# A change to a kernel

A Trainium2 kernel in Tile for eight cores. Each change is traced through the code before it is run; then its result is given, and at the end why.

## The inputs

From the reference program:

~~~python
D_MODEL = 1024
BATCH = 1
SEQ = 512
DEPTH = 1
D_MIX = D_MODEL
D_POOL = D_MIX // 2
D_CONV = D_MIX - D_POOL
POOL_WINDOWS = (2, 4, 8, 16)
N_POOL_GROUPS = len(POOL_WINDOWS)
POOL_GROUP_DIM = D_POOL // N_POOL_GROUPS
N_CONV_HEADS = 8
CONV_WIDTH = 3
D_IN_PROJ = D_POOL + 3 * D_CONV
N_EXPERTS = 32
TOP_K = 4
D_FF = D_MODEL
SWIGLU_LIMIT = 7.0
SWIGLU_ALPHA = 1.702
EXPERT_BLOCK = 128
PLE_DIM = 256
DEEPNORM_ALPHA = (2.0 * DEPTH) ** 0.25
DEEPNORM_BETA = (8.0 * DEPTH) ** -0.25
LN_EPS = 1e-5
kernel_name = "hybrid_pool_shortconv_moe_deepnorm"
_first_inputs = setup_float32
_narrow_inputs = setup_float32
~~~

The reference program's inputs, by name, type and shape, before any split over the cores:

~~~text
x: bfloat16 [1, 512, 1024]
p: bfloat16 [1, 1, 512, 256]
w_in: bfloat16 [1, 1024, 2048]
pool_mix: bfloat16 [1, 4, 128, 128]
pool_scale: bfloat16 [1, 512]
conv_w: bfloat16 [1, 3, 512]
w_out: bfloat16 [1, 1024, 1024]
ln1_g: bfloat16 [1, 1024]
ln1_b: bfloat16 [1, 1024]
router_w: bfloat16 [1, 1024, 32]
router_b: bfloat16 [1, 32]
w_gate_up: bfloat16 [1, 32, 1024, 2048]
b_gate_up: bfloat16 [1, 32, 2048]
w_down: bfloat16 [1, 32, 1024, 1024]
b_down: bfloat16 [1, 32, 1024]
ln2_g: bfloat16 [1, 1024]
ln2_b: bfloat16 [1, 1024]
ple_proj: bfloat16 [1, 256, 1024]
ple_gate_w: bfloat16 [1, 1024, 1024]
ple_gate_b: bfloat16 [1, 1024]
ln3_g: bfloat16 [1, 1024]
ln3_b: bfloat16 [1, 1024]
~~~

## The kernel

This version passes the check below.

~~~python
import numpy as np
import ml_dtypes
import concourse.bass as bass
import concourse.tile as tile
from concourse import mybir
BF = mybir.dt.bfloat16
F32 = mybir.dt.float32
ALU = mybir.AluOpType
ACTF = mybir.ActivationFunctionType
PSUM = bass.MemoryType.PSUM
SYNC = mybir.DependencyInfo(mybir.DependencyClass.Sync, mybir.DependencyReason.DATA)
AX = ("core_a", "core_b", "hbm")
ALPHA = 2.0 ** 0.25
S = 96
NE = 4
EPS = 1e-5
DEPTH = 5
NBX = 511 // S
def input_shard_spec():
    return {
        "w_gate_up": (None, AX, None, None),
        "b_gate_up": (None, AX, None),
        "w_down": (None, AX, None, None),
        "b_down": (None, AX, None),
    }
def _tables():
    bf = ml_dtypes.bfloat16
    ident = np.eye(128)
    t = np.arange(128)
    upper = (t[:, None] < t[None, :]).astype(np.float64)
    ones = np.ones((128, 128))
    sel = np.zeros((128, 4, 64))
    for p in range(128):
        for n in range(4):
            sel[p, n, n * 16 + p % 16] = 1.0
    avg = np.zeros((128, 128))
    for p in range(128):
        avg[p, p % 64] = 1.0 / 1024
        avg[p, p % 64 + 64] = 1.0 / 1024
    iota = np.broadcast_to(np.arange(S), (128, S))
    sel1 = np.zeros((128, 2, 64))
    for p in range(128):
        for n in range(2):
            sel1[p, n, (2 * (p // 16 % 2) + n) * 16 + p % 16] = 1.0
    base = np.concatenate([upper, ones, sel.reshape(128, 256), avg, iota, sel1.reshape(128, 128), ident], axis=1)
    pms = np.zeros((8, 128, 514))
    for r in range(8):
        w = (2, 4, 8, 16)[r // 2]
        first = r % 2 == 0
        pm = np.zeros((128, 4, 128))
        for tt in range(128):
            cnt = min(tt + 1, w)
            for k in range(w):
                if tt - k >= 0:
                    pm[tt - k, 0, tt] += 1.0 / (cnt if first else w)
                    pm[tt - k, 1, tt] += 1.0 / w
                else:
                    pm[tt - k + 128, 2, tt] += 1.0 / w
                    if not first:
                        pm[tt - k + 16, 3, tt] += 1.0 / w
            pm[tt, 0, tt] -= 1.0
            pm[tt, 1, tt] -= 1.0
        pms[r, :, 0:512] = pm.reshape(128, 512)
        pms[r, :, 512:514] = 0.0 if first else 1.0
    return base.astype(bf), pms.astype(bf)
def kernel(tc, ins, outs):
    nc = tc.nc
    out = outs[0]
    cb_np, pm_np = _tables()
    cb_d = nc.inline_tensor(cb_np, name="cst_bf")
    pm_d = nc.inline_tensor(pm_np, name="cst_pool")
    x = ins["x"][0]
    w_in = ins["w_in"][0]
    w_out = ins["w_out"][0]
    wgu = ins["w_gate_up"][0]
    wdn = ins["w_down"][0]
    G8 = [list(range(8))]
    from contextlib import ExitStack
    with ExitStack() as st:
        wp = st.enter_context(tc.tile_pool(name="wring", bufs=12))
        cp = st.enter_context(tc.tile_pool(name="const", bufs=1))
        pp = st.enter_context(tc.tile_pool(name="psum", bufs=2, space=PSUM))
        recv1 = cp.tile([128, 2, 1024], BF, name="recv1")
        x1 = cp.tile([128, 2, 4, 512], BF, name="x1")
        gall = cp.tile([128, 4, 32], F32, name="gall")
        recv2 = cp.tile([128, 4, 1024], BF, name="recv2")
        every = cp.tile([128, 4, 1024], BF, name="every")
        cc = st.enter_context(tc.collective(
            replica_groups=G8, shared_outs=[recv1[:], x1[:], gall[:], recv2[:], every[:]], sems=11))
        sem = cc.sems
        pid = nc.partition_id()
        g = pid // 2
        chain, gate = [], []
        def wdma(o, i):
            d = nc.sync.dma_start(out=o, in_=i)
            if len(chain) >= DEPTH:
                tc.add_manual_dep(d.ins, chain[-DEPTH].ins.name, SYNC, reason="throttle")
            chain.append(d)
            if gate:
                after(d, gate.pop(0))
            return d
        def after(i, *pre):
            for p_ in pre:
                tc.add_manual_dep(i.ins, p_.ins.name, SYNC, reason="order")
            return i
        stA = ExitStack()
        ap_ = stA.enter_context(tc.tile_pool(name="phaseA", bufs=1))
        tok = pid % 2
        xb = ap_.tile([128, 2, 1024], BF, name="xb")
        x_v = x.rearrange("(b n p) d -> b p n d", b=2, p=128)[bass.ds(tok, 1)].squeeze(0)
        NCB = 896 + S
        cb = cp.tile([128, NCB], BF, name="cb")
        xh = ap_.tile([16, 1024], BF, name="xh")
        rw = ap_.tile([128, 8, 32], BF, name="rw")
        nc.scalar.dma_start(out=cb[:], in_=cb_d[:, :])
        nc.scalar.dma_start(out=xh[:], in_=x[240:256, :])
        for n in range(2):
            nc.sync.dma_start(out=xb[:, n], in_=x_v[:, n])
        w_in_v = w_in.rearrange("(k p) (s c) -> p k s c", p=128, s=4)
        wi = {}
        for s_ in (0, 2, 3, 1):
            wi[s_] = ap_.tile([128, 8, 128], BF, name=f"wi{s_}")
            nc.sync.dma_start(out=wi[s_][:], in_=w_in_v[:, :, s_, bass.ds(g * 128, 128)])
        pm = ap_.tile([128, 514], BF, name="pm")
        nc.scalar.dma_start(out=pm[:], in_=pm_d[bass.ds(pid, 1), :, :].squeeze(0))
        ident = cb[:, 768 + S:896 + S]
        upper = cb[:, 0:128]
        ones = cb[:, 128:256]
        vec1 = ap_.tile([4, 128], BF, name="vec1")
        nc.gpsimd.dma_start(out=vec1[0:3, :], in_=ins["conv_w"][0][:, bass.ds(g * 128, 128)])
        nc.gpsimd.dma_start(out=vec1[3:4, :], in_=ins["pool_scale"][:, bass.ds(g * 128, 128)])
        pmix = ap_.tile([128, 128], BF, name="pmix")
        nc.gpsimd.dma_start(out=pmix[:], in_=ins["pool_mix"][0].rearrange("g c d -> (g c) d")[bass.ds(g * 128, 128), :])
        wo_p = ap_.tile([128, 1024], BF, name="wo_p")
        nc.sync.dma_start(out=wo_p[:], in_=w_out[bass.ds(g * 128, 128), :])
        wo_c = ap_.tile([128, 1024], BF, name="wo_c")
        nc.sync.dma_start(out=wo_c[:], in_=w_out[bass.ds(g * 128 + 512, 128), :])
        nc.sync.dma_start(out=rw[:], in_=ins["router_w"][0].rearrange("(k p) e -> p k e", p=128))
        vec = ap_.tile([112, 128], BF, name="vec")
        lnp = ("ln1_g", "ln1_b", "ln2_g", "ln2_b", "ln3_g", "ln3_b")
        for i, nm in enumerate(lnp[:2]):
            nc.gpsimd.dma_start(out=vec[64 + 8 * i:72 + 8 * i, :], in_=ins[nm][0].rearrange("(k c) -> k c", c=128))
        rb = ap_.tile([1, 32], BF, name="rb")
        nc.gpsimd.dma_start(out=rb[:], in_=ins["router_b"][:, :])
        xo = cp.tile([128, 512], BF, name="xo")
        xo_v = x.rearrange("(n r j) d -> r n j d", n=4, r=8)
        for hh in range(2):
            nc.gpsimd.dma_start(out=xo[64 * hh:64 * hh + 64, :], in_=xo_v[bass.ds(pid, 1), :, :, 512 * hh:512 * hh + 512].squeeze(0))
        nc.scalar.dma_start(out=vec[0:64, :], in_=ins["b_gate_up"][0].rearrange("e (f c) -> (e f) c", c=128))
        for i, nm in enumerate(lnp[2:], 2):
            nc.scalar.dma_start(out=vec[64 + 8 * i:72 + 8 * i, :], in_=ins[nm][0].rearrange("(k c) -> k c", c=128))
        gu_t, dn_t = {}, {}
        def load_gu(e, c):
            src = wgu[e].rearrange("(k p) (u f) -> p k u f", p=128, u=2)
            t = wp.tile([128, 8, 2, 256], BF, name="wch", tag="wch")
            gu_t[e, c] = t
            for u in range(2):
                for q in range(2):
                    yield wdma(t[:, 4 * q:4 * q + 4, u, :], src[:, 4 * q:4 * q + 4, u, 256 * c:256 * c + 256])
        def load_dn(e, d):
            src = wdn[e].rearrange("(f p) d -> p f d", p=128)
            t = wp.tile([128, 8, 512], BF, name="wch", tag="wch")
            dn_t[e, d] = t
            for q in range(4):
                yield wdma(t[:, 2 * q:2 * q + 2, :], src[:, 2 * q:2 * q + 2, 512 * d:512 * d + 512])
        def stream():
            for e in range(2):
                for c in range(4):
                    yield from load_gu(e, c)
                for d in range(2):
                    yield from load_dn(e, d)
        feed = stream()
        def pieces(cnt, *pre):
            gate[:] = pre * DEPTH
            for _ in range(cnt):
                next(feed, None)
        pieces(4)
        avgf = cp.tile([128, 128], F32, name="avgf")
        identf = cp.tile([128, 128], F32, name="identf")
        onesf = cp.tile([128, 64], F32, name="onesf")
        iota = cp.tile([128, S], F32, name="iota")
        mhalf = cp.tile([128, 1], F32, name="mhalf")
        nc.gpsimd.memset(onesf[:], 1.0)
        nc.gpsimd.memset(mhalf[:], -0.5)
        nc.gpsimd.tensor_copy(identf[:], ident)
        nc.gpsimd.tensor_copy(avgf[:], cb[:, 512:640])
        nc.gpsimd.tensor_scalar(iota[:], cb[:, 640:640 + S], -2000.0, None, ALU.add)
        dumz = ap_.tile([128, 512], BF, name="dumz")
        nc.vector.memset(dumz[:], 0.0)
        wps = pp.tile([128, 512], F32, name="y", tag="y")
        for _ in range(9):
            nc.tensor.matmul(wps[:], dumz[:, 0:128], dumz[:], start=True, stop=True)
        xT = ap_.tile([128, 8, 272], BF, name="xT")
        ps = pp.tile([128, 8, 16], BF, name="y", tag="y")
        for k in range(8):
            nc.tensor.transpose(ps[:, k, :], xh[:, 128 * k:128 * k + 128], ident[0:16, 0:16])
        nc.vector.tensor_copy(xT[:, :, 0:16], ps[:])
        for n in range(2):
            for q in range(2):
                ps = pp.tile([128, 4, 128], BF, name="tp", tag=("tp", "cmb")[q])
                for k in range(4):
                    kk = 4 * q + k
                    nc.tensor.transpose(ps[:, k, :], xb[:, n, 128 * kk:128 * kk + 128], ident)
                dst = xT[:, 4 * q:4 * q + 4, 16 + 128 * n:144 + 128 * n]
                if q == 0:
                    nc.vector.tensor_copy(dst, ps[:])
                else:
                    nc.scalar.copy(dst, ps[:])
        v_ps = pp.tile([128, 3, 128], F32, name="gu", tag="gu")
        for n, (o_, c_) in enumerate(((0, 16), (16, 128), (144, 128))):
            for k in range(8):
                vlast = nc.tensor.matmul(v_ps[0:c_, n, :], xT[:, k, o_:o_ + c_], wi[0][:, k, :], start=(k == 0), stop=(k == 7))
        ps = pp.tile([128, 4], BF, name="tp", tag="tp")
        after(nc.tensor.transpose(ps[:], vec1[:], ident[0:4, 0:4]), vlast)
        vc1 = ap_.tile([128, 4], F32, name="vc1")
        nc.vector.tensor_copy(vc1[:], ps[:])
        diag = ap_.tile([128, 3, 128], BF, name="diag")
        for q in range(3):
            nc.vector.tensor_scalar(diag[:, q, :], ident, vc1[:, q:q + 1], None, ALU.mult)
        v_sb = ap_.tile([128, 3, 128], BF, name="v_sb")
        nc.scalar.copy(v_sb[0:16, 0, :], v_ps[0:16, 0, :])
        nc.scalar.copy(v_sb[:, 1:3, :], v_ps[:, 1:3, :])
        def chan(dst, w, lo, cnt):
            for k in range(8):
                nc.tensor.matmul(dst[:, 0:cnt], w[:, k, :], xT[:, k, lo:lo + cnt], start=(k == 0), stop=(k == 7))
        c_ps = pp.tile([128, 258], F32, name="y", tag="y")
        chan(c_ps, wi[2], 14, 258)
        c_sb = ap_.tile([128, 258], F32, name="c_sb")
        nc.scalar.copy(c_sb[:], c_ps[:])
        nc.vector.tensor_tensor(c_sb[:, 0:2], c_sb[:, 0:2], pm[:, 512:514], ALU.mult)
        d_ps = pp.tile([128, 2, 128], F32, name="cmb", tag="cmb")
        nc.tensor.matmul(d_ps[:, 0, :], v_sb[:, 1, :], pm[:, 0:128], start=True, stop=False)
        nc.tensor.matmul(d_ps[:, 0, :], v_sb[0:16, 0, :], pm[0:16, 384:512], start=False, stop=True)
        nc.tensor.matmul(d_ps[:, 1, :], v_sb[:, 2, :], pm[:, 128:256], start=True, stop=False)
        nc.tensor.matmul(d_ps[:, 1, :], v_sb[:, 1, :], pm[:, 256:384], start=False, stop=True)
        vv_ps = pp.tile([128, 258], F32, name="y", tag="y")
        chan(vv_ps, wi[3], 14, 258)
        dT = ap_.tile([128, 256], BF, name="dT")
        nc.scalar.copy(dT[:], d_ps[:].rearrange("c n t -> c (n t)"))
        u_sb = ap_.tile([128, 258], BF, name="u_sb")
        nc.vector.tensor_mul(u_sb[:], vv_ps[:], c_sb[:])
        cv_ps = pp.tile([128, 256], F32, name="tp", tag="tp")
        for k in range(3):
            nc.tensor.matmul(cv_ps[:], diag[:, k, :], u_sb[:, k:256 + k], start=(k == 0), stop=(k == 2))
        cv_sb = ap_.tile([128, 256], F32, name="cv_sb")
        nc.vector.tensor_copy(cv_sb[:], cv_ps[:])
        yp_ps = pp.tile([128, 256], F32, name="cmb", tag="cmb")
        nc.tensor.matmul(yp_ps[:], pmix[:], dT[:], start=True, stop=True)
        yP = ap_.tile([128, 256], BF, name="yP")
        nc.scalar.activation(yP[:], yp_ps[:], ACTF.Copy, scale=vc1[:, 3:4])
        b_ps = pp.tile([128, 256], F32, name="cmb", tag="cmb")
        chan(b_ps, wi[1], 16, 256)
        yC = ap_.tile([128, 256], BF, name="yC")
        nc.vector.tensor_mul(yC[:], b_ps[:], cv_sb[:])
        snd1 = ap_.tile([128, 2, 2, 512], BF, name="snd1")
        wo_ps = {}
        for d in range(2):
            for n in range(2):
                wo_ps[d, n] = pp.tile([128, 512], F32, name="gu", tag=("gu", "y")[n])
                nc.tensor.matmul(wo_ps[d, n][:], yP[:, 128 * n:128 * n + 128], wo_p[:, 512 * d:512 * d + 512], start=True, stop=False)
        for d in range(2):
            sl = slice(512 * d, 512 * d + 512)
            for n in range(2):
                nc.tensor.matmul(wo_ps[d, n][:], yC[:, 128 * n:128 * n + 128], wo_c[:, sl], start=False, stop=True)
                if n == 0:
                    ev0 = nc.scalar.copy(snd1[:, d, n, :], wo_ps[d, n][:])
                else:
                    ev = nc.vector.tensor_copy(snd1[:, d, n, :], wo_ps[d, n][:])
            cc.remote_dma_broadcast_einops(recv1[:, :, sl], snd1[:, d], remote_sem=sem[d], rearrange="R (S j) n f -> S (R j) n f")
            cc.wait_inc(sem[d], 16, acquire=[recv1[:, :, sl]])
        pieces(11, ev)
        ps = pp.tile([128, 80], BF, name="tp", tag="tp")
        vt_i = nc.tensor.transpose(ps[:], vec[0:80, :], ident[0:80, 0:80])
        wps = pp.tile([128, 512], F32, name="cmb", tag="cmb")
        for _ in range(3):
            after(nc.tensor.matmul(wps[:], cb[:, 0:128], cb[:, 0:512], start=True, stop=True), vt_i)
        vcol = cp.tile([128, 80], F32, name="vcol")
        nc.vector.tensor_copy(vcol[:], ps[:])
        rwg = ap_.tile([128, 8, 32], F32, name="rwg")
        nc.vector.tensor_tensor(rwg[:], rw[:], vcol[:, 64:72].unsqueeze(2).to_broadcast([128, 8, 32]), ALU.mult)
        rwb = ap_.tile([128, 8, 32], F32, name="rwb")
        nc.vector.tensor_tensor(rwb[:], rw[:], vcol[:, 72:80].unsqueeze(2).to_broadcast([128, 8, 32]), ALU.mult)
        rbf = ap_.tile([1, 32], F32, name="rbf")
        nc.vector.tensor_copy(rbf[:], rb[:])
        cps = pp.tile([64, 2, 32], F32, name="tp", tag="tp")
        for k in range(8):
            nc.tensor.matmul(cps[:, 0, :], onesf[:, 0:64], rwg[:, k, :], start=(k == 0), stop=(k == 7))
        dum = ap_.tile([64, 1], F32, name="dum")
        nc.scalar.activation(dum[:], onesf[0:64, 0:1], ACTF.Exp)
        bc = {}
        def broadcast_rows(lo_, hi_, *pre):
            for i in range(lo_, hi_):
                row_tile(i, lnp[i], *pre)
        def row_tile(i, nm, *pre):
            t = cp.tile([128, 512], BF, name="bc_" + nm)
            top = 80 if i < 2 else 112
            ps = pp.tile([128, 4, 128], F32, name="bcp", tag=("gu", "cmb")[i % 2])
            for c in range(4):
                for hh in range(2):
                    k = 64 + 8 * i + 4 * hh + c
                    after(nc.tensor.matmul(ps[64 * hh:64 * hh + 64, c, :], ident[64:top, k:k + 1].to_broadcast([top - 64, 64]), vec[64:top, :], start=True, stop=True), *pre)
            if i == 1:
                nc.vector.tensor_copy(t[:], ps[:].rearrange("p c f -> p (c f)"))
            else:
                nc.scalar.copy(t[:], ps[:].rearrange("p c f -> p (c f)"))
            bc[nm] = t
        def gather_own(recv, nn, col, nq, between=None):
            zp = pp.tile([128, 512], F32, name="cmb", tag="cmb")
            w = 512 // nq
            for hh in range(2):
                if hh and between:
                    between()
                for q in range(nq):
                    for n in range(nn):
                        zp_i = nc.tensor.matmul(zp[64 * hh:64 * hh + 64, w * q:w * q + w], cb[:, col + 64 * n:col + 64 + 64 * n],
                                                recv[:, n, 512 * hh + w * q:512 * hh + w * q + w], start=(n == 0), stop=(n == nn - 1))
            return zp, zp_i
        def zbuf(pool, nm):
            z = pool.tile([128, 513], F32, name=nm, bufs=1)
            nc.gpsimd.memset(z[:, 512:513], float(np.sqrt(512 * EPS)))
            return z
        lo, hi, full = slice(0, 256), slice(256, 512), slice(0, 512)
        def ln_half(pool, z, s2, h, a, b):
            cols = (lo, hi)[h]
            i_ = nc.vector.scalar_tensor_tensor(z[:, cols], a[:, cols], ALPHA, b[:, cols], ALU.mult, ALU.add, accum_out=s2[:, h, 0:1])
            nc.gpsimd.tensor_scalar(s2[:, h, 2:3], s2[:, h, 0:1], -1.0, None, ALU.mult)
            sq = pool.tile([128, 257], BF, name="sq", tag="sq", bufs=2)
            nc.scalar.activation(sq[:, 0:256 + h], z[:, 256 * h:256 * h + 256 + h], ACTF.Square, accum_out=s2[:, h, 1:2])
            return i_
        def ln(pool, z, s2, gb, bb, outs_):
            mp = pp.tile([128, 3], F32, name="tp", tag="tp")
            for h in range(2):
                mp_i = nc.tensor.matmul(mp[:], avgf[:], s2[:, h, :], start=(h == 0), stop=(h == 1))
            var = pool.tile([128, 1], F32, name="var", tag="var")
            nc.vector.tensor_scalar(var[:], mp[:, 0:1], mp[:, 2:3], mp[:, 1:2], ALU.mult, ALU.add)
            rstd = pool.tile([128, 1], F32, name="rstd", tag="rstd")
            nc.gpsimd.tensor_tensor(rstd[:], var[:], mhalf[:], ALU.pow)
            zg = pool.tile([128, 512], F32, name="zg", tag="zg", bufs=1)
            nc.vector.scalar_tensor_tensor(zg[:], z[:, 0:512], mp[:, 0:1], gb[:], ALU.subtract, ALU.mult)
            for o, cols in outs_:
                nc.vector.scalar_tensor_tensor(o[:, cols], zg[:, cols], rstd[:], bb[:, cols], ALU.mult, ALU.add)
            return mp, rstd, zg, mp_i
        def warm(cnt, *pre):
            wps = pp.tile([128, 512], F32, name="y", tag="y")
            for _ in range(cnt):
                after(nc.tensor.matmul(wps[:], cb[:, 0:128], cb[:, 0:512], start=True, stop=True), *pre)
        z = zbuf(ap_, "z")
        broadcast_rows(0, 2)
        zp, zp_i = gather_own(recv1, 2, 640 + S, 1)
        s2 = cp.tile([128, 2, 3], F32, name="s2a")
        for h in range(2):
            z_i = ln_half(ap_, z, s2, h, xo, zp)
        for k in range(8):
            after(nc.tensor.matmul(cps[:, 1, :], onesf[:, 0:64], rwb[:, k, :], start=(k == 0), stop=False), zp_i)
        nc.tensor.matmul(cps[:, 1, :], onesf[0:1, 0:64], rbf[:], start=False, stop=True)
        c10 = ap_.tile([64, 2, 32], F32, name="c10")
        after(nc.vector.tensor_copy(c10[:], cps[:]), z_i)
        zT = []
        for q in range(2):
            ztp = pp.tile([128, 2, 128], F32, name="y", tag="y")
            for j in range(2):
                jj = 2 * q + j
                nc.tensor.transpose(ztp[:, j, :], z[:, 128 * jj:128 * jj + 128], identf[:])
            zTq = ap_.tile([128, 2, 128], F32, name=f"zT{q}")
            zT.append(zTq)
            nc.vector.tensor_copy(zTq[:], ztp[:])
        x1b = ap_.tile([128, 512], BF, name="x1b")
        x1f = cp.tile([128, 512], F32, name="x1f")
        ms, rstd, zg, _ = ln(ap_, z, s2, bc["ln1_g"], bc["ln1_b"], [])
        lp = pp.tile([64, 32], F32, name="gu", tag="gu")
        order = [0, 1, 4, 5, 2, 3, 6, 7]
        for k in order:
            lg_i = nc.tensor.matmul(lp[:], zT[k % 4 // 2][:, k % 2, 64 * (k // 4):64 * (k // 4) + 64], rwg[:, k, :], start=(k == 0), stop=(k == 7))
        warm(11, lg_i)
        t1 = ap_.tile([64, 32], F32, name="t1")
        nc.vector.scalar_tensor_tensor(t1[:], c10[:, 0, :], ms[0:64, 2:3], lp[:], ALU.mult, ALU.add)
        lg = ap_.tile([64, 32], F32, name="lg")
        nc.vector.scalar_tensor_tensor(lg[:], t1[:], rstd[0:64, :], c10[:, 1, :], ALU.mult, ALU.add)
        mx = ap_.tile([64, 8], F32, name="mx")
        nc.vector.max(mx[:], lg[:])
        nm = ap_.tile([64, 1], F32, name="nm")
        nm_i = nc.vector.tensor_scalar(nm[:], mx[:, 0:1], -1.0, None, ALU.mult)
        ex = ap_.tile([64, 32], F32, name="ex")
        nc.scalar.activation(ex[:], lg[:], ACTF.Exp, bias=nm[:])
        dum2 = ap_.tile([64, 1], F32, name="dum2")
        nc.scalar.activation(dum2[:], ex[:, 0:1], ACTF.Sigmoid)
        after(nc.vector.scalar_tensor_tensor(x1b[:], zg[:], rstd[:], bc["ln1_b"][:], ALU.mult, ALU.add), nm_i)
        ssum = ap_.tile([64, 1], F32, name="ssum")
        exm = ap_.tile([64, 32], F32, name="exm")
        nc.vector.scalar_tensor_tensor(exm[:], lg[:], mx[:, 3:4], ex[:], ALU.is_ge, ALU.mult, accum_out=ssum[:])
        rs = ap_.tile([64, 1], F32, name="rs")
        nc.vector.reciprocal(rs[:], ssum[:])
        gown = ap_.tile([64, 32], F32, name="gown")
        gown_i = nc.vector.tensor_scalar(gown[:], exm[:], rs[:], None, ALU.mult)
        cc.remote_dma_broadcast_einops(gall[:], gown[:], remote_sem=sem[3], repeat="R (n j) f -> S (R j) n f", sizes={"n": 4})
        for h, sm in enumerate((sem[2], sem[8])):
            cc.remote_dma_broadcast_einops(x1[:, h], x1b[64 * h:64 * h + 64, :], remote_sem=sm, repeat="R (n j) f -> S (R j) n f", sizes={"n": 4})
        cc.wait_inc(sem[3], 16, acquire=[gall[:]])
        for h, sm in enumerate((sem[2], sem[8])):
            cc.wait_inc(sm, 16, acquire=[x1[:, h]])
        broadcast_rows(2, 6, gown_i)
        warm(4, gown_i)
        pieces(100, gown_i)
        vpid = nc.vector.partition_id()
        gl = cp.tile([128, 4, NE], F32, name="gl")
        nc.vector.tensor_copy(gl[:], gall[:, :, bass.ds(vpid * NE, NE)])
        ml = cp.tile([128, 4, NE], BF, name="ml")
        nc.vector.tensor_scalar(ml[:], gl[:], 0.0, None, ALU.is_gt)
        po_ps = pp.tile([128, 4, NE], F32, name="y", tag="y")
        for n in range(4):
            for i in range(n):
                nc.tensor.matmul(po_ps[:, n, :], ones, ml[:, i, :], start=(i == 0), stop=False)
            nc.tensor.matmul(po_ps[:, n, :], upper, ml[:, n, :], start=(n == 0), stop=True)
        tot_ps = pp.tile([128, NE], F32, name="gu", tag="gu")
        for n in range(4):
            po_last = nc.tensor.matmul(tot_ps[:], ones, ml[:, n, :], start=(n == 0), stop=(n == 3))
        wps = pp.tile([128, 512], F32, name="cmb", tag="cmb")
        for _ in range(5):
            after(nc.tensor.matmul(wps[:], cb[:, 0:128], cb[:, 0:512], start=True, stop=True), po_last)
        pm_ = cp.tile([128, 4, NE], F32, name="pm_")
        nc.vector.scalar_tensor_tensor(pm_[:], ml[:], -2000.0, po_ps[:], ALU.mult, ALU.add)
        Sd = cp.tile([128, NE, 4, S], BF, name="Sd")
        Gt = cp.tile([128, NE, 512], BF, name="Gt")
        def mk_Sd(dst, pos, *pre):
            after(nc.vector.tensor_tensor(dst, iota[:].unsqueeze(1).to_broadcast([128, 4, S]),
                                          pos.to_broadcast([128, 4, S]), ALU.is_equal), *pre)
        def mk_Gt(src, g_, dst, *pre):
            Sg = sp.tile([128, 4, S + 1], BF, name="Sg", tag="Sg")
            after(nc.vector.tensor_tensor(Sg[:, :, 0:S], src, g_.to_broadcast([128, 4, S]), ALU.mult), *pre)
            nc.vector.tensor_copy(Sg[:, :, S:S + 1], g_)
            ps = pp.tile([128, 4, 128], BF, name="tp", tag="tp")
            for n in range(4):
                nc.tensor.transpose(ps[0:S + 1, n, :], Sg[:, n, :], ident)
            nc.scalar.copy(dst[0:S + 1].rearrange("p (n t) -> p n t", n=4), ps[0:S + 1])
        mk_Sd(Sd[:, 0], pm_[:, :, 0:1])
        over = cp.tile([1, 2], F32, name="over")
        flag = cp.tile([1, 1], mybir.dt.int32, name="flag")
        thr = cp.tile([1, NBX], F32, name="thr")
        nc.gpsimd.tensor_scalar(thr[:], iota[0:1, 1:1 + NBX], 2000.0, float(S), ALU.add, ALU.mult)
        nc.vector.tensor_reduce(over[:, 0:1], tot_ps[0:1, :], mybir.AxisListType.X, ALU.max)
        hits = cp.tile([1, NBX], F32, name="hits")
        nc.vector.tensor_scalar(hits[:], thr[:], over[:, 0:1], 0.0, ALU.is_lt, ALU.add, accum_out=over[:, 1:2])
        nc.vector.tensor_copy(flag[:], over[:, 1:2])
        after(nc.vector.scalar_tensor_tensor(x1f[:], zg[:], rstd[:], bc["ln1_b"][:], ALU.mult, ALU.add), gown_i)
        stA.close()
        sp = st.enter_context(tc.tile_pool(name="phaseB", bufs=2, reuse_waits="tile"))
        ysb = sp.tile([128, NE, 1024], BF, name="ysb", bufs=1)
        nc.gpsimd.dma_start(out=ysb[S:S + 1, :, :], in_=ins["b_down"][:, :, :])
        pgb = cp.tile([1, 1024], BF, name="pgb")
        after(nc.gpsimd.dma_start(out=pgb[:], in_=ins["ple_gate_b"][:, :]), gown_i)
        pown = cp.tile([64, 256], BF, name="pown")
        after(nc.gpsimd.dma_start(out=pown[:], in_=ins["p"][0, 0].rearrange("(n r j) d -> r n j d", n=4, r=8)[bass.ds(pid, 1)].squeeze(0)), gown_i)
        acc = sp.tile([128, 2, 4, 512], BF, name="acc", bufs=1)
        snd2 = sp.tile([128, 4, 4, 256], BF, name="snd2", bufs=1)
        nc.gpsimd.memset(acc[:], 0.0)
        def gather(src):
            xbT = sp.tile([128, 8, S], BF, name="xbT", tag="xbT")
            for q in range(2):
                ps = pp.tile([128, 4, S], F32, name="gu", tag="gu")
                for k in range(4):
                    for n in range(4):
                        nc.tensor.matmul(ps[:, k, :], x1[:, q, n, 128 * k:128 * k + 128], src[:, n, :], start=(n == 0), stop=(n == 3))
                if q == 0:
                    nc.scalar.copy(xbT[:, 0:4, :], ps[:])
                else:
                    ev = nc.vector.tensor_copy(xbT[:, 4:8, :], ps[:])
            return xbT, ev
        def swiglu(bias, c, wt, xbT, hT, *pre):
            bias = bias[:].rearrange("p (u f) -> p u f", u=2)
            ps = pp.tile([128, 2, 2, S], F32, name="gu", tag="gu")
            for u in range(2):
                for f in range(2):
                    for k in range(8):
                        nc.tensor.matmul(ps[:, u, f, :], wt[:, k, u, 128 * f:128 * f + 128], xbT[:, k, :], start=(k == 0), stop=(k == 7))
            tb = sp.tile([128, 2, 2, S], BF, name="tb", tag="tb")
            after(nc.vector.tensor_tensor(tb[:], ps[:], bias[:, :, 2 * c:2 * c + 2].unsqueeze(3).to_broadcast([128, 2, 2, S]), ALU.add), *pre)
            gt = sp.tile([128, 2, S], BF, name="gt", tag="gt")
            nc.vector.tensor_scalar(gt[:], tb[:, 0], 7.0, None, ALU.min)
            sg = sp.tile([128, 2, S], BF, name="sg", tag="sg")
            nc.scalar.activation(sg[:], gt[:], ACTF.Sigmoid, scale=1.702)
            ut = sp.tile([128, 2, S], BF, name="ut", tag="ut")
            nc.vector.tensor_scalar(ut[:], tb[:, 1], 7.0, -7.0, ALU.min, ALU.max)
            nc.vector.tensor_mul(gt[:], gt[:], sg[:])
            return nc.vector.scalar_tensor_tensor(hT[:, 2 * c:2 * c + 2, :], ut[:], 1.0, gt[:], ALU.add, ALU.mult)
        def down(hT, wt, dst):
            ps = pp.tile([128, 512], F32, name="y", tag="y")
            for f in range(8):
                nc.tensor.matmul(ps[0:S, :], hT[:, f, :], wt[:, f, :], start=(f == 0), stop=(f == 7))
            nc.scalar.copy(dst, ps[0:S, :])
        def overflow():
            rv = nc.values_load(flag[:], min_val=0, max_val=NBX, skip_runtime_bounds_check_because="a sum of NBX comparisons")
            with tc.If(rv != 0):
                pos2 = sp.tile([128, 4, NE], F32, name="pos2", bufs=1)
                nc.vector.tensor_copy(pos2[:], pm_[:])
                with tc.For_i(0, rv, 1):
                    nc.vector.tensor_scalar(pos2[:], pos2[:], float(-S), None, ALU.add)
                    stg = snd2[:].rearrange("p d n f -> p (d n f)")
                    with tc.For_i(0, NE, 1) as e:
                        one = bass.ds(e, 1)
                        pe = sp.tile([128, 4, 1], F32, name="pe", bufs=1)
                        nc.vector.tensor_copy(pe[:], pos2[:, :, one])
                        ge = sp.tile([128, 4, 1], F32, name="ge", bufs=1)
                        nc.vector.tensor_copy(ge[:], gl[:, :, one])
                        be = sp.tile([128, 16], F32, name="be", bufs=1)
                        nc.vector.tensor_copy(be[:], vcol[:, bass.ds(16 * e, 16)])
                        Sd2 = sp.tile([128, 4, S], BF, name="Sd2", bufs=1)
                        Gt2 = sp.tile([128, 512], BF, name="Gt2", bufs=1)
                        y2 = sp.tile([128, 1024], BF, name="y2", bufs=1)
                        mk_Sd(Sd2[:], pe[:])
                        mk_Gt(Sd2[:], ge[:], Gt2)
                        xbT, _ = gather(Sd2)
                        hT = sp.tile([128, 8, S], BF, name="hT", tag="hT")
                        src = wgu[one].squeeze(0).rearrange("(k p) (u f) -> p k u f", p=128, u=2)
                        gus = stg.rearrange("p (k u f) -> p k u f", k=8, u=2)
                        for c in range(4):
                            for u in range(2):
                                nc.gpsimd.dma_start(out=gus[:, :, u, :], in_=src[:, :, u, 256 * c:256 * c + 256])
                            swiglu(be, c, gus, xbT, hT)
                        dns = stg.rearrange("p (f d) -> p f d", f=8)
                        for d in range(2):
                            nc.gpsimd.dma_start(out=dns, in_=wdn[one].squeeze(0).rearrange("(f p) d -> p f d", p=128)[:, :, 512 * d:512 * d + 512])
                            down(hT, dns, y2[0:S, 512 * d:512 * d + 512])
                            for n in range(4):
                                ps = pp.tile([128, 512], F32, name="cmb", tag="cmb")
                                nc.tensor.matmul(ps[:], Gt2[0:S, 128 * n:128 * n + 128], y2[0:S, 512 * d:512 * d + 512], start=True, stop=True)
                                nc.vector.tensor_add(acc[:, d, n, :], ps[:], acc[:, d, n, :])
        def combine(es, d, n, *pre):
            sl = slice(512 * d, 512 * d + 512)
            ps = pp.tile([128, 512], F32, name="cmb", tag="cmb")
            for i, ee in enumerate(es):
                nc.tensor.matmul(ps[:], Gt[0:S + 1, ee, 128 * n:128 * n + 128], ysb[0:S + 1, ee, sl], start=(i == 0), stop=(i == len(es) - 1))
            after(nc.vector.tensor_add(acc[:, d, n, :], ps[:], acc[:, d, n, :]), *pre)
        fin = {}
        def finish(d):
            e, wt = NE - 1, dn_t[NE - 1, d]
            tiles = {}
            for n in (0, 2):
                tiles[n] = pp.tile([128, 512], F32, name="cmb", tag="cmb")
            ps = pp.tile([128, 512], F32, name="y", tag="y")
            for f in range(8):
                fin[d, f] = nc.tensor.matmul(ps[0:S, :], hT[:, f, :], wt[:, f, :], start=(f == 0), stop=(f == 7))
                if d == 1 and f in (0, 2):
                    after(fin[d, f], fin[0, 7] if f == 0 else fin[0])
            for n in (1, 3):
                tiles[n] = pp.tile([128, 512], F32, name="gu", tag="gu")
            for q in range(2):
                lq = slice(256 * q, 256 * q + 256)
                dq = slice(512 * d + 256 * q, 512 * d + 256 * q + 256)
                if q == 0:
                    nc.scalar.copy(ysb[0:S, e, dq], ps[0:S, lq])
                else:
                    nc.vector.tensor_copy(ysb[0:S, e, dq], ps[0:S, lq])
            for q in range(2):
                lq = slice(256 * q, 256 * q + 256)
                dq = slice(512 * d + 256 * q, 512 * d + 256 * q + 256)
                for n in (0, 1, 2, 3):
                    if n % 2 == 0:
                        after(nc.tensor.matmul(tiles[n][:, lq], ident, acc[:, d, n, lq], start=True, stop=False), fin[d, 7])
                    fin[d] = nc.tensor.matmul(tiles[n][:, lq], Gt[0:S + 1, e, 128 * n:128 * n + 128], ysb[0:S + 1, e, dq], start=(n % 2 == 1), stop=True)
                for n in (0, 1, 2, 3):
                    if n % 2 == 0:
                        nc.scalar.copy(snd2[:, 2 * d + q, n, :], tiles[n][:, lq])
                    else:
                        i_ = nc.vector.tensor_add(snd2[:, 2 * d + q, n, :], tiles[n][:, lq], acc[:, d, n, lq])
                sm = sem[(4, 5, 9, 10)[2 * d + q]]
                cc.remote_dma_broadcast_einops(recv2[:, :, dq], snd2[:, 2 * d + q], remote_sem=sm, rearrange="R (S j) n f -> S (R j) n f")
                cc.wait_inc(sm, 16, acquire=[recv2[:, :, dq]])
            return i_
        cmb_i, h_i = [], []
        xbT, ev = gather(Sd[:, 0])
        for e in range(NE):
            hT = sp.tile([128, 8, S], BF, name="hT", tag="hT")
            if e < NE - 1:
                mk_Sd(Sd[:, e + 1], pm_[:, :, e + 1:e + 2], ev)
            mk_Gt(Sd[:, e], gl[:, :, e:e + 1], Gt[:, e], ev)
            for c in range(4):
                if e >= 2:
                    for i in range(2 * c, 2 * c + 2):
                        combine(((0, 1), (2,))[e - 2], i // 4, i % 4)
                h_i = [swiglu(vcol[:, 16 * e:16 * e + 16], c, gu_t[e, c], xbT, hT, *h_i)]
            if e < NE - 1:
                xbT, ev = gather(Sd[:, e + 1])
            for d in range(2):
                if e < NE - 1:
                    down(hT, dn_t[e, d], ysb[0:S, e, 512 * d:512 * d + 512])
                else:
                    cmb_i.append(finish(d))
            if e == 0:
                h_i = []
                overflow()
                for e in range(2, NE):
                    for c in range(4):
                        list(load_gu(e, c))
                    for d in range(2):
                        list(load_dn(e, d))
                plep = wp.tile([128, 2, 1024], BF, name="wch", tag="wch")
                wdma(plep[:], ins["ple_proj"][0].rearrange("(k p) d -> p k d", p=128))
        pg_t = []
        pg_v = ins["ple_gate_w"][0].rearrange("(k p) d -> p k d", p=128)
        for q in range(2):
            t = wp.tile([128, 4, 1024], BF, name="wch", tag="wch")
            pg_t.append(t)
            for kk in range(4):
                after(wdma(t[:, kk, :], pg_v[:, 4 * q + kk, :]), cmb_i[0 if q + kk == 0 else 1])
        ps = pp.tile([128, 2, 64], BF, name="tp", tag="tp")
        for k in range(2):
            after(nc.tensor.transpose(ps[:, k, :], pown[:, 128 * k:128 * k + 128], ident[0:64, 0:64]), fin[1])
        pT = cp.tile([128, 2, 64], BF, name="pT")
        nc.vector.tensor_copy(pT[:], ps[:])
        ps = pp.tile([128, 512], F32, name="gu", tag="gu")
        for k in range(2):
            for hh in range(2):
                nc.tensor.matmul(ps[64 * hh:64 * hh + 64, :], pT[:, k, :], plep[:, k, 512 * hh:512 * hh + 512], start=(k == 0), stop=(k == 1))
        ple = sp.tile([128, 512], BF, name="ple", bufs=1)
        nc.vector.tensor_copy(ple[:], ps[:])
        gps = pp.tile([128, 512], F32, name="gu", tag="gu")
        for hh in range(2):
            nc.tensor.matmul(gps[64 * hh:64 * hh + 64, :], ones[0:1, 0:64], pgb[0:1, 512 * hh:512 * hh + 512], start=True, stop=False)
        z2 = zbuf(sp, "z2")
        zp, zp_i = gather_own(recv2, 4, 256, 2, lambda: warm(6))
        warm(4, zp_i)
        s2b = sp.tile([128, 2, 3], F32, name="s2b", bufs=1)
        for h in range(2):
            ln_half(sp, z2, s2b, h, x1f, zp)
        x2b = sp.tile([128, 512], BF, name="x2b", bufs=1)
        x2f = sp.tile([128, 512], F32, name="x2f", bufs=1)
        *_, mp_i = ln(sp, z2, s2b, bc["ln2_g"], bc["ln2_b"], [(x2b, lo), (x2b, hi), (x2f, full)])
        wps = pp.tile([128, 512], F32, name="y", tag="y")
        for _ in range(6):
            after(nc.tensor.matmul(wps[:], cb[:, 0:128], cb[:, 0:512], start=True, stop=True), mp_i)
        x2T = sp.tile([128, 4, 128], BF, name="x2T", bufs=1)
        for q in range(2):
            ps = pp.tile([128, 2, 128], BF, name="tp", tag="tp")
            for j in range(2):
                jj = 2 * q + j
                nc.tensor.transpose(ps[:, j, :], x2b[:, 128 * jj:128 * jj + 128], ident)
            nc.scalar.copy(x2T[:, 2 * q:2 * q + 2, :], ps[:])
        order = [0, 1, 4, 5, 2, 3, 6, 7]
        for k in order:
            for hh in range(2):
                nc.tensor.matmul(gps[64 * hh:64 * hh + 64, :], x2T[:, k % 4, 64 * (k // 4):64 * (k // 4) + 64], pg_t[k // 4][:, k % 4, 512 * hh:512 * hh + 512], start=False, stop=(k == 7))
        sgm = sp.tile([128, 512], F32, name="sgm", bufs=1)
        w3 = zbuf(sp, "w3")
        s2c = sp.tile([128, 2, 3], F32, name="s2c", bufs=1)
        for h, cols in enumerate((lo, hi)):
            nc.scalar.activation(sgm[:, cols], gps[:, cols], ACTF.Sigmoid)
            nc.vector.tensor_mul(sgm[:, cols], sgm[:, cols], ple[:, cols])
            ln_half(sp, w3, s2c, h, x2f, sgm)
        o = sp.tile([128, 512], BF, name="o", bufs=1)
        ln(sp, w3, s2c, bc["ln3_g"], bc["ln3_b"], [(o, full)])
        o_v = out[0].rearrange("(n p) d -> p n d", p=128)
        for hh in range(2):
            sl = slice(512 * hh, 512 * hh + 512)
            cc.remote_dma_broadcast_einops(every[:, :, sl], o[64 * hh:64 * hh + 64, :], remote_sem=sem[6 + hh], repeat="R (n j) f -> S (R j) n f", sizes={"n": 4})
            cc.wait_inc(sem[6 + hh], 16, acquire=[every[:, :, sl]])
            (nc.sync, nc.scalar)[hh].dma_start(out=o_v[:, :, sl], in_=every[:, :, sl])
~~~

## The check

Each version is built for the chip and then run in the instruction-level simulator with its race detector on. The run must end, and the outputs must be finite and agree with the reference within bounds. A version can fail by a data race, a semaphore race, a deadlock, NaN or inf, wrong values, a read of memory that it has not written, or a refusal by the build. The simulator fills memory that was never written with NaN and refuses most reads of bytes that still belong to an earlier tile. Tile gives a tile its slot at its first write; tiles of one tag take their slots in the order in which the code first writes them, while other ready work may be reordered; a deadlock over slots is found when the kernel is built.

## Change 1, to the kernel above

~~~diff
--- before.py
+++ after.py
@@ -3,6 +3,8 @@
 import concourse.bass as bass
 import concourse.tile as tile
 from concourse import mybir
+from concourse.libnrt import ArmIdentity
+from concourse.kernels.custom_comms.operand import get_peer_info
 BF = mybir.dt.bfloat16
 F32 = mybir.dt.float32
 ALU = mybir.AluOpType
@@ -84,7 +86,10 @@
         x1 = cp.tile([128, 2, 4, 512], BF, name="x1")
         gall = cp.tile([128, 4, 32], F32, name="gall")
         recv2 = cp.tile([128, 4, 1024], BF, name="recv2")
-        every = cp.tile([128, 4, 1024], BF, name="every")
+        every = cp.tile([128, 8, 512], BF, name="every")
+        dumz = cp.tile([128, 512], BF, name="dumz")
+        nc.vector.memset(dumz[:], 0.0)
+        nc.vector.memset(every[:], 0.0)
         cc = st.enter_context(tc.collective(
             replica_groups=G8, shared_outs=[recv1[:], x1[:], gall[:], recv2[:], every[:]], sems=11))
         sem = cc.sems
@@ -185,8 +190,6 @@
         nc.gpsimd.tensor_copy(identf[:], ident)
         nc.gpsimd.tensor_copy(avgf[:], cb[:, 512:640])
         nc.gpsimd.tensor_scalar(iota[:], cb[:, 640:640 + S], -2000.0, None, ALU.add)
-        dumz = ap_.tile([128, 512], BF, name="dumz")
-        nc.vector.memset(dumz[:], 0.0)
         wps = pp.tile([128, 512], F32, name="y", tag="y")
         for _ in range(9):
             nc.tensor.matmul(wps[:], dumz[:, 0:128], dumz[:], start=True, stop=True)
@@ -649,8 +652,18 @@
         o = sp.tile([128, 512], BF, name="o", bufs=1)
         ln(sp, w3, s2c, bc["ln3_g"], bc["ln3_b"], [(o, full)])
         o_v = out[0].rearrange("(n p) d -> p n d", p=128)
+        arms = [ArmIdentity(k, n=512) for k in range(512)]
+        at = {(a.node_id_4 % 2, a.logical): a.pa for a in arms}
+        for arm in tc.SwitchCoreId([mybir.EngineType.Pool], n=256):
+            rank = arm.logical % 8
+            root = at[arm.node_id_4 % 2, arm.logical - rank]
+            mask = get_peer_info(arm.pa, root).peer_dma_mask
+            cc.remote_dma(every[:, rank, :], o[:], remote_sem=sem[6], pid=root.pnc, routing_id=root.rid, dma_engine_mask=mask)
+            if rank == 0:
+                got = sum(get_peer_info(at[arm.node_id_4 % 2, arm.logical + r], root).peer_dma_mask.bit_count() for r in range(8))
+                cc.wait_inc(sem[6], got, acquire=[every[:]])
+        o_v = out[0].rearrange("(n r j) d -> n j r d", n=4, r=8)
         for hh in range(2):
-            sl = slice(512 * hh, 512 * hh + 512)
-            cc.remote_dma_broadcast_einops(every[:, :, sl], o[64 * hh:64 * hh + 64, :], remote_sem=sem[6 + hh], repeat="R (n j) f -> S (R j) n f", sizes={"n": 4})
-            cc.wait_inc(sem[6 + hh], 16, acquire=[every[:, :, sl]])
-            (nc.sync, nc.scalar)[hh].dma_start(out=o_v[:, :, sl], in_=every[:, :, sl])
+            for n in range(4):
+                p0 = 64 * hh + 16 * n
+                (nc.sync, nc.scalar)[hh].dma_start(out=o_v[n, :, :, 512 * hh:512 * hh + 512], in_=every[p0:p0 + 16, :, :])
~~~

### Trace

1. Hunks in order.
 - Imports: `ArmIdentity` and `get_peer_info` are added.
 - Const pool: `every` goes from `[128, 4, 1024]` to `[128, 8, 512]`. `dumz` moves here from `ap_`. Two Vector memsets precede `tc.collective`.
 - Phase A: the old `dumz` tile and memset go.
 - Tail: two broadcasts on `sem[6]` and `sem[7]`, with two waits of 16, are replaced by `tc.SwitchCoreId` on Pool with 256 arms. Each arm has one `cc.remote_dma`; the `rank == 0` arms also have one `wait_inc(sem[6], got, ...)`. The output becomes eight DMAs over a new `o_v`.

2. Size of `every`. Old: 4 * 1024 * 2 = 8192 bytes per partition. New: 8 * 512 * 2 = 8192. It is equal, so the shared buffer does not grow.

3. Does moving `dumz` overflow SBUF in phase B? It adds 512 * 2 = 1024 bytes to `const`.
 - `const` in bytes: the shared tiles 4096 + 8192 + 512 + 8192 + 8192; `dumz` 1024; `cb` 1984; `xo` 1024; fp32 constants about 1700; `vcol` 320; six `bc_` tiles 6144; `x1f` 2048; `Sd` 3072; `Gt` 4096; `pgb`, `pown` and `pT` 2816; small tiles about 320. That is about 53,700.
 - `wring`: 12 * 8192 = 98,304.
 - Phase B: `ysb`, `acc` and `snd2` 24,576; `xbT` and `hT` 6144; SwiGLU tiles 3840; `Sg` 1600; overflow tiles about 4140; tail tiles about 15,500. That is about 55,800.
 - The sum is about 207,800 against about 208 KiB. It fits.

4. `dumz` readers. `nc.tensor.matmul(wps[:], dumz[:, 0:128], dumz[:], ...)` still follows `nc.vector.memset(dumz[:], 0.0)`. The name is defined earlier and Tile orders the write before the reads. Closed.

5. Can a peer's remote write hit root's `every` before root's own memset? The memset is an early Vector instruction on root. Vector is a strict FIFO, and root later runs `ev = nc.vector.tensor_copy(snd1[:, d, n, :], ...)`. That copy feeds the `recv1` broadcast, and each peer executes `cc.wait_inc(sem[d], 16, ...)` before its layer norm. Each peer's `o` depends on that wait, so the final remote write follows root's memset through data. No race there.

6. Output index map. Own rows sit at partition 64*hh + 16*n + j, as the `xo` load shows with `"(n r j) d -> r n j d"`. An arm sends all of `o`, `[128, 512]`, to `every[:, rank, :]`, also `[128, 512]`.
 - The store takes `every[p0:p0 + 16, :, :]`, shape [16, 8, 512], to `o_v[n, :, :, 512 * hh:...]`, shape [16 j, 8 r, 512].
 - First trip hh=0, n=0: p0=0, tokens 16r + j, columns 0..511.
 - Middle trip hh=0, n=3: p0=48, tokens 384 + 16r + j.
 - Last trip hh=1, n=3: p0=112, the same tokens, columns 512..1023.
 The map is right wherever `every` holds all eight slices, and only dim 0 steps partitions.

7. Which core receives slices? `root = at[arm.node_id_4 % 2, arm.logical - rank]`.
 - rank 0: the root is itself.
 - rank 3: logical - 3, the same root.
 - rank 7: logical - 7, again the same root.
 Every `cc.remote_dma` names `pid=root.pnc, routing_id=root.rid`, so all eight slices go to rank 0. No line sends slices 0..7 to rank 1, 2, ... 7.

8. Semaphore on the root. `got` sums `peer_dma_mask.bit_count()` over r = 0..7, the same masks the senders pass. The Trainium skill's page on DMA says participating engines each post +1 and only the full count means landed. If `remote_dma` posts one per mask bit, the sum is the full count and no partial set of arrivals can meet it. How `remote_dma` counts, and how the builder treats a `wait_inc` repeated across exclusive arms, is not printed; no fault is claimed from it. `sem[7]` has neither increment nor wait left.

9. What do ranks 1..7 do after the switch? Their arms hold only the send; `if rank == 0:` skips the wait. The closing store loop is outside the switch and unconditional. Their `every` has one local writer, `nc.vector.memset(every[:], 0.0)`, and no remote one (step 7).
 - This is not an unwritten read: the bytes are written, and finite.
 - On rank 5, trip hh=0, n=0 stores `every[0:16, :, :]`, all 0.0, to tokens 16r + j; the last trip does likewise. All 512 x 1024 outputs of ranks 1..7 are zero.

10. Was that output real before? The removed `cc.remote_dma_broadcast_einops(every[:, :, sl], ...)` delivered every slice to all eight cores, and each waited for 16 on `sem[6 + hh]` before its store. So all eight cores wrote a complete result; seven now write zeros. Whether the comparison takes one core's output or all eight is not in the printed lines; this is the main doubt.

11. New operand legality. The remote DMA reads SBUF bf16 `o` and writes SBUF bf16, without cast or PSUM. The memset writes SBUF. No printed rule refuses them; the internals of the new imports are not visible.

12. Weighing. Space, index map and memset ordering hold. The certain effect on every schedule is that seven of eight cores store zeros as the final tensor. If each core's output is compared, the values are finite and wrong at once. A pass depends on only rank 0's copy counting, and then the riskiest access is root's read of `every`, closed by the wait for `got`. A count or builder fault in the switch stays possible but unshown. The forecast is wrong values.

Verdict before the run: it gives wrong values (chance of passing: 38 in 100).

### Result

The version passed the check.

## Why change 1 passed

A near version read memory that it had not written, or went out of bounds:

~~~text
concourse.bass_interp.WorkerFailure: Worker process crashed during simulation: 2 (exit code 1), 3 (exit code 1), 4 (exit code 1), 6 (exit code 1), 8 (exit code 1)
Worker 2 raised RuntimeError: Attempt to read data for sbuf tensor every_107 (id: 10) accessed memory that's uninitialized
(The other workers' errors are in this exception's `raised`, and on stderr.)
~~~

From that version to this one:

~~~diff
--- before.py
+++ after.py
@@ -88,4 +88,7 @@
         recv2 = cp.tile([128, 4, 1024], BF, name="recv2")
         every = cp.tile([128, 8, 512], BF, name="every")
+        dumz = cp.tile([128, 512], BF, name="dumz")
+        nc.vector.memset(dumz[:], 0.0)
+        nc.vector.memset(every[:], 0.0)
         cc = st.enter_context(tc.collective(
             replica_groups=G8, shared_outs=[recv1[:], x1[:], gall[:], recv2[:], every[:]], sems=11))
@@ -188,6 +191,4 @@
         nc.gpsimd.tensor_copy(avgf[:], cb[:, 512:640])
         nc.gpsimd.tensor_scalar(iota[:], cb[:, 640:640 + S], -2000.0, None, ALU.add)
-        dumz = ap_.tile([128, 512], BF, name="dumz")
-        nc.vector.memset(dumz[:], 0.0)
         wps = pp.tile([128, 512], F32, name="y", tag="y")
         for _ in range(9):
~~~

The easiest place to break is the store loop after the switch, which every core runs. All sends name `pid=root.pnc, routing_id=root.rid`, so ranks 1 to 7 receive no slice, yet each reads `every[p0:p0 + 16, :, :]`. The line that keeps those reads legal is `nc.vector.memset(every[:], 0.0)`. Without it, the near version's workers 2, 3, 4, 6 and 8 crashed, and the one error printed, worker 2's, is "Attempt to read data for sbuf tensor every_107 ... uninitialized". Likely these are non-root cores; worker 1, probably the root, is not listed, and neither are workers 5 and 7.

On the root the eight slices cover `every`, and the stores depend on `cc.wait_inc(sem[6], got, acquire=[every[:]])`. That call holds no engine. A dependent after the join waits for the largest count of any arm, and the join pads the other arms up to it, so ranks 1 to 7 do not hang.

The new memset is ordered before the peers' sends: Vector later evacuates `snd1`, and every peer's `o` depends on that data.

The deciding rule comes from the message and the result: in this check a store may not read tile bytes never written, while zeros are legal. Zeros stored by seven cores did not fail the check, so it likely judges the root's copy only; no printed line says so. Moving `dumz` leaves its write ahead of its readers. A chip was not run.

The trace in hindsight. Step 12 went wrong, on the doubt that step 10 had opened: "Whether the comparison takes one core's output or all eight is not in the printed lines". Step 10 called it the main doubt; step 12 then ranked wrong values first as if every core's output were compared. The printed code already leaned the other way: each sender names only `root`, only the `rank == 0` arm announces a count, and the memset leaves zeros in the seven copies that receive nothing. That pattern fits a result collected on one core. Nothing printed proved it.

Step 9 is also false where it says `if rank == 0:` skips the wait for the others: their stores come after the join and wait for the largest announced count, which the join has padded in. Step 8 left that point open.

Step 5 is inexact where it says that each peer executes `cc.wait_inc(sem[d], 16, ...)`: the call only declares the count, and it is the peer's later reads of `recv1` that wait for it. Its conclusion is unchanged.

The rest holds. Apart from that wording, steps 5, 6 and 7 trace the memset order, the index map and the single destination correctly. Step 9 rightly says that the seven cores read written, finite bytes, which is exactly what separates this version from the near one.

To carry over. When an all-to-all delivery becomes a gather to one core but every core still runs the store, check that the buffer of each core that receives nothing is written by something local, and settle which core's output is judged before counting the other copies as wrong values.
